# A change to a kernel

A Trainium2 kernel in raw Bass for eight cores. Each change is traced through the code before it is run; then its result is given, and at the end why.

## The inputs

From the reference program:

~~~python
D_MODEL = 1024
BATCH = 1
SEQ = 2048
DEPTH = 1
CHUNK = 64
HEAD_DIM = 64
N_HEADS_A = 8
KV_A = 2
GROUP_A = N_HEADS_A // KV_A
WINDOW = 128
WINDOW_CHUNKS = WINDOW // CHUNK
N_HEADS_B = 8
Q_BLOCK = 128
WIDTH_A = N_HEADS_A * HEAD_DIM
WIDTH_B = N_HEADS_B * HEAD_DIM
MIX_WIDTH = WIDTH_A + WIDTH_B
D_FF = ((8 * D_MODEL + 3 * 256 - 1) // (3 * 256)) * 256
SPLITS = (WIDTH_A, KV_A * HEAD_DIM, KV_A * HEAD_DIM, WIDTH_B, WIDTH_B, WIDTH_B, N_HEADS_B)
IN_COLS = sum(SPLITS)
EPS = 1e-6
ATTN_SCALE = HEAD_DIM ** -0.5
NEG_INF = -1e30
kernel_name = 'hybrid_swa_sink_fox_adaln_block'
_drawn_inputs = setup_inputs
def setup_inputs(seed: int = 0) -> dict:
    key = jax.random.key(seed)
    ks = jax.random.split(key, 16)
    nrm = jax.random.normal
    D = D_MODEL
    return {
        'x': nrm(ks[0], (BATCH, SEQ, D), jnp.float32),
        'c': nrm(ks[1], (BATCH, D), jnp.float32),
        'w_ada': nrm(ks[2], (DEPTH, D, 6 * D), jnp.float32) * D ** -0.5,
        'b_ada': 0.02 * nrm(ks[3], (DEPTH, 6 * D), jnp.float32),
        'g_norm_mix': 1.0 + 0.02 * nrm(ks[4], (DEPTH, D), jnp.float32),
        'w_in': nrm(ks[5], (DEPTH, D, IN_COLS), jnp.float32) * D ** -0.5,
        'b_forget': jax.random.uniform(ks[6], (DEPTH, N_HEADS_B), jnp.float32, 1.0, 4.0),
        'sinks': 0.5 * nrm(ks[7], (DEPTH, N_HEADS_A), jnp.float32),
        'g_grp_a': 1.0 + 0.02 * nrm(ks[8], (DEPTH, WIDTH_A), jnp.float32),
        'g_grp_b': 1.0 + 0.02 * nrm(ks[9], (DEPTH, WIDTH_B), jnp.float32),
        'w_out': nrm(ks[10], (DEPTH, MIX_WIDTH, D), jnp.float32) * MIX_WIDTH ** -0.5,
        'g_norm_ffn': 1.0 + 0.02 * nrm(ks[11], (DEPTH, D), jnp.float32),
        'w_gate_up': nrm(ks[12], (DEPTH, D, 2 * D_FF), jnp.float32) * D ** -0.5,
        'w_down': nrm(ks[13], (DEPTH, D_FF, D), jnp.float32) * D_FF ** -0.5,
        'g_final': 1.0 + 0.02 * nrm(ks[14], (D,), jnp.float32),
    }
def setup_inputs(seed=0):
    import zlib
    import numpy as np
    out = dict(_drawn_inputs(seed))
    spreads = {}
    factors = {'g_norm_mix': 4.794,
     'sinks': 8.0,
     'g_grp_a': 7.115,
     'g_grp_b': 7.728,
     'g_norm_ffn': 4.846,
     'g_final': 2.917}
    for name, (base, spread) in spreads.items():
        noise = np.random.default_rng([zlib.crc32(name.encode()), seed]).standard_normal(out[name].shape)
        drawn = base * np.exp(spread * noise) if base else spread * noise
        out[name] = __import__('jax').numpy.asarray(drawn.astype(out[name].dtype))
    for name, factor in factors.items():
        out[name] = (out[name] * factor).astype(out[name].dtype)
    return out
~~~

## The kernel

This version passes the check below. Parts that the changes do not touch are left out, as marked.

~~~python
from contextlib import ExitStack
import concourse.bass as bass
from concourse import mybir
from concourse.alu_op_type import AluOpType as ALU
F32 = mybir.dt.float32
F32R = mybir.dt.float32r
ACT = mybir.ActivationFunctionType
AXX = mybir.AxisListType.X
CORES = 8
P = 128
D = 1024
S = 2048
HD = 64
HA, KVA, HB = 8, 2, 8
# ... lines 15 to 17 left out
EPS = 1e-6
SCALE = HD ** -0.5
INV_SCALE = 8.0
NEG = -1e30
DT = D // P
# ... lines 23 to 29 left out
OWN = 2 * P
GROUP = 4 * P
HALF = 2 * P
NG = S // GROUP
NPAIR = HB // 2
# ... lines 35 to 37 left out
V_BADA, V_GMIX, V_GFFN, V_GGRP = 0, 16, 24, 32
V_ROWS = 40
RAW, MISC = 3, 3
# ... lines 41 to 48 left out
        self.ones = self.sbuf("ones", [P, P])
        self.eps = self.sbuf("eps", [P, 1])
        self.cols = self.sbuf("cols", [P, V_ROWS])
        self.mod = self.sbuf("mod", [P, 48])
        self.c_act = self.sbuf("c_act", [P, DT])
        self.a_mix = self.sbuf("a_mix", [P, DT])
# ... lines 55 to 71 left out
class Plan:
    TILES_V = 6
    def __init__(self):
# ... lines 75 to 81 left out
        tick = {job: n for n, job in enumerate(self.dense)}
        base = [tick["v", g, 0, 0] for g in range(NG)]
        self.base = base
        self.units = [("a", 0, j, s) for j in range(4) for s in range(2)]
        at = [tick["va", 1] + u for u in range(8)]
# ... lines 87 to 131 left out
        NT = max(max(c_at), len(self.dense) - 1) + 2
        extra = {n: [] for n in range(NT)}
        loads = {n: [] for n in range(NT)}
        place = 0
        for n in range(3, len(U)):
            place = max(place, self.w_free[n] + 1)
            extra[place].append(("w", n))
            if n + RAW < len(U):
                loads[place + 1].append(("raw", n + RAW))
# ... lines 141 to 153 stand in the diff
            for i in range(4):
                extra[h32 + i].append(("h32", n, i))
            for i in range(2):
                extra[hl + i].append(("hl", n, i))
            if n + 2 < self.NH:
                loads[hl + 3].append(("x", n + 2))
        self.slot_free = {3: tick["va", 2], 4: tick["q", 7]}
# ... lines 161 to 176 stand in the diff
        self.gates_at = {base[g] + 6: g for g in range(NG)}
        for g in range(NG):
            extra[base[g] + 4].append(("fd", g))
            loads[base[g] + 6].append(("nf", g))
        for u, (kind, g, p, s) in enumerate(self.units):
# ... lines 182 to 187 left out
        for v, first in enumerate((base[0] + 9, base[1] + 3, base[2] + 8, base[3] + 2)):
            for i in range(DT):
                n = v * DT + i
                extra[first + i].append(("lp", n))
                if n + MISC < NLATE:
                    loads[first + i + 1].append(("late_in", n + MISC))
            self.late_sum_at[first + DT] = v
# ... lines 195 to 201 stand in the diff
        out = []
        for k in range(NT):
            if 0 < k <= len(self.dense):
                out.append(("ev", k - 1))
# ... lines 206 to 220 left out
        self.items = out
        self.acc = ["tab", "scale", "shift", ("shift_end", 0), ("shift_end", 1)]
        for item in out:
# ... lines 224 to 237 left out
        self.A = {job: n for n, job in enumerate(self.acc)}
def stage_mix(k, d, y, gate_row, ahead, base):
    nc = k.nc
    plan = Plan()
    A, NU, units, dense = plan.A, plan.NU, plan.units, plan.dense
    NACC = 3
    NSLOT = 3
    N_ADA, ADA_RING = 2 * DT, 10
    top = [base]
    def at(name, shape, dt=F32, offset=None):
        size = 4
        for n in shape[1:]:
            size *= n
        if offset is None:
            offset = top[0]
            top[0] = -(-(offset + size) // 32) * 32
        return nc.alloc_sbuf_tensor_at(name, shape, dt, offset=offset)
    xs = [at(f"x_half{s}", [P, DT, HALF]) for s in range(2)]
# ... lines 256 to 261 stand in the diff
        h_lo.append(at(f"h_lo{s}", [P, DT, HALF], F32R))
    halo_hi = at("halo_hi", [P, DT, P], F32R, offset=h_at + 2 * DT * HALF * 4)
    halo_lo = at("halo_lo", [P, DT, P], F32R, offset=h_at + 2 * DT * HALF * 4 + DT * P * 4)
    q_b = at("q_b", [P, NPAIR, 2, OWN], F32R)
    acc0 = at("ada_sum", [P, 2 * D], offset=top[0])
    bias = [at(f"bias{s}", [P, 2, GROUP]) for s in range(3)]
# ... lines 268 to 289 left out
    lsoft = at("forget_soft", [P, HB, 4])
    before = at("forget_before", [P, HB, 4])
    total = at("forget_total", [P, HB])
    del8 = at("forget_step", [P, NG, HB])
# ... lines 294 to 300 stand in the diff
    with ExitStack() as st:
        acc = k.banks("p_acc", NACC, st)
        sc = k.banks("p_sc", 2, st)
# ... lines 304 to 310 stand in the diff
    ada_in, raw_in, x_in, st_in = k.sems("ada_in", ADA_RING), k.sems("raw_in", RAW), k.sems("x_in", 2), k.sems("st_in", MISC)
    bias_in, rr_in, late_in = k.sems("bias_in", 3), k.sems("rr_in", 2), k.sems("late_in", MISC)
    LAST_ST = plan.stats[-1][0] + 4
    a_view = d["w_ada"].rearrange("o (p t) n -> p (o t) n", t=DT)
    hi_jobs = [n for n, job in enumerate(plan.acc) if job[0] in ("q", "ka", "va", "v", "k")]
# ... lines 316 to 321 stand in the diff
            return halo_hi, halo_lo, w
        return h_hi[slot], h_lo[slot], w
    def rr_part(n):
        kind, g, w, slot = plan.halves[n]
# ... lines 326 to 350 left out
    def job_out(job, bank):
        if job[0] == "q":
            dst = q_a if job[1] < 4 else q_b
# ... lines 354 to 364 left out
        cols = slice(x * HALF, (x + 1) * HALF)
# ... lines 366 to 370 left out
    def readers_done(eng, job):
        if job[0] == "k" and (job[1] or job[2] >= 2):
            g, p = (job[1], job[2] - 2) if job[2] >= 2 else (job[1] - 1, job[2] + 2)
            eng.wait_ge(E["s_done"], max(u for u, unit in enumerate(units) if unit[0:3] == ("b", g, p)) + 1)
# ... lines 375 to 382 left out
    with nc.Block() as block:
        @block.sync
        def _(sp):
            def load_x(n):
                kind, g, w, _ = plan.halves[n]
                src = d["x_halo"] if kind == "halo" else d["x_half"][0 if kind == "own" else n - 1]
                if n >= 2:
                    if n - 2 < plan.FAST:
                        sp.wait_ge(E["lo_f"], (n - 1) * DT)
                    else:
                        sp.wait_ge(E["h_lo_slow"], 2 * slow_index(n - 2) + 2)
                sp.dma_start(xs[n % 2][:, :, 0:w], src.rearrange("p (t n) -> p t n", t=DT)).then_inc(x_in[n % 2], 16)
# ... lines 395 to 401 stand in the diff
                sp.dma_start(raw[n % RAW][:, 0:DT * unit_width(n)], raw_src(n)).then_inc(raw_in[n % RAW], 16)
            def load_ada(s):
                if s >= ADA_RING:
                    sp.wait_ge(E["ada_acc"], s - ADA_RING + 1)
# ... lines 406 to 420 stand in the diff
                    sp.wait_ge(E["scaled"], 4 * DT)
                elif g == 4:
                    sp.wait_ge(E["t1"], 2)
                src = d["rs_rows"][g, 0:n, :].rearrange("n p -> (n p)").partition_broadcast(P)
                sp.dma_start(rr[g % 2][:, 0:n * P], src).then_inc(rr_in[g % 2], 16)
            def load_late(n):
                v, t = divmod(n, DT)
                if n >= MISC:
                    sp.wait_ge(E["late_acc"], n - MISC + 1)
                col = plan.LATE[v] * D
                sp.dma_start(misc[n % MISC][:, :], a_view[:, t, col:col + D]).then_inc(late_in[n % MISC], 16)
            def load_bias(u):
# ... lines 433 to 435 left out
                if kind == "a":
                    src, dst = d["band"][s, j], bias[u % 3][:, :, 0:2 * P]
                else:
                    src, dst = d["nf_rows"][g, 2 * j:2 * j + 2, :].partition_broadcast(P), bias[u % 3][:, :, :]
# ... lines 440 to 487 stand in the diff
                elif item[0] == "rsave":
                    save_rstd(item[1])
                elif item[0] == "rload":
                    load_rstd(item[1])
# ... lines 492 to 504 left out
                elif item[0] == "late0" or item[0] == "late1" and item[1] < 3:
# ... lines 506 to 508 left out
                    sp.dma_start(late[0:1, :], d["b_ada"][:, col:col + D]).then_inc(E["late_in_row"], 16)
                    if v == 0:
                        sp.wait_ge(E["sq_done"], LAST_ST)
                        for n in range(MISC):
                            load_late(n)
            sp.wait_ge(E["h_lo_slow"], 2 * (plan.NH - plan.FAST))
            sp.dma_start(ahead.raw0[:, 0:KG * D].rearrange("p (t c) -> p t c", c=D),
# ... lines 516 to 522 stand in the diff
                nc.gpsimd.tensor_tensor(w_lo[:, slot, :, 0:w], raw_part(n), f32(w_hi[:, slot, :, 0:w]), ALU.subtract)\
                  .then_inc(E["w_lo"], 1)
            for n in range(3):
                low_w(n)
            for item in plan.items:
                if item[0] == "w":
                    low_w(item[1])
                elif item[0] == "t1":
# ... lines 531 to 537 stand in the diff
                    _, n, i = item
                    hh, hl, w = h_parts(n)
                    rows = slice(i * DT // 2, (i + 1) * DT // 2)
                    pool.wait_ge(E["h_hi_slow"], 2 * slow_index(n) + i + 1)
                    nc.gpsimd.tensor_tensor(hl[:, rows, :], xs[n % 2][:, rows, :], f32(hh[:, rows, :]), ALU.subtract)\
                      .then_inc(E["h_lo_slow"], 1)
                elif item[0] == "mk":
                    u = item[1]
                    pool.wait_ge(bias_in[u % 3], load_count(u, 3))
                    pool.wait_ge(E["mask_in"], 16 * (units[u][1] + 1))
                    nc.gpsimd.tensor_tensor(bias[u % 3][:, :, :], bias[u % 3][:, :, :],
                                            mask[:, :].unsqueeze(1).to_broadcast([P, 2, GROUP]), ALU.add).then_inc(E["masked"], 1)
                elif item[0] == "late0" or item[0] == "late1" and item[1] < 3:
# ... lines 551 to 553 left out
                    else:
                        last = ("l", v - 1, 0 if plan.LATE[v - 1] in (3, 4) else 1)
                        pool.wait_ge(E["job_free"], A[last] + 1)
                    nc.gpsimd.memset(late[:, :], 0.0).then_inc(E["late_cleared"], 1)
        @block.tensor
        def _(pe):
            def bank_of(n):
                if n >= NACC:
                    pe.wait_ge(E["job_free"], n - NACC + 1)
                return acc[n % NACC]
            def columns(n, w, count):
                bank = bank_of(n)
                for i in range(count):
                    last = nc.tensor.matmul(bank[:, i:i + 1], w[:, i * P:(i + 1) * P], k.ones[:, 0:1], start=True, stop=True)
# ... lines 568 to 579 stand in the diff
            columns(A["shift"], acc0[:, 0:D], DT)
            pe.wait_ge(ada_in[(N_ADA - 1) % ADA_RING], load_count(N_ADA - 1, ADA_RING))
            for part in range(2):
                bank = bank_of(A["shift_end", part])
# ... lines 584 to 586 left out
                last.then_inc(E["job_done"], 1)
# ... lines 588 to 593 left out
            def job(tick):
# ... lines 595 to 610 left out
                elif job[0] == "va":
# ... lines 612 to 614 left out
                    cols = slice(i * P, (i + 1) * P)
                    hh, hl = (own_hi[:, :, cols], own_lo[:, :, cols]) if i < 2 else (halo_hi[:, :, :], halo_lo[:, :, :])
# ... lines 617 to 619 left out
                elif job[0] == "v":
                    _, g, pn, b = job
                    hh, hl, n_half = group_half(g, b // 2)
# ... lines 623 to 626 left out
                    cols = slice(b % 2 * P, (b % 2 + 1) * P)
# ... lines 628 to 631 left out
                else:
                    _, g, p, x = job
                    hh, hl, n_half = group_half(g, x)
# ... lines 635 to 641 left out
            def scores(u):
# ... lines 643 to 645 left out
                cols = slice(s * P, (s + 1) * P)
                if kind == "a":
                    pe.wait_ge(E["job_free"], max(A["q", j], A["ka",]) + 1)
                    for i, (qp, kp) in enumerate(((0, 0), (0, 1), (1, 0))):
                        for hd in range(2):
                            rows = slice(hd * HD, (hd + 1) * HD)
                            keys = k_a[rows, kp, :].rearrange("p (b c) -> p b c", c=P)[:, s::2 - s, :]
                            last = nc.tensor.matmul(sc[hd][:, 0:2 * P], q_a[rows, j, qp, cols], keys, start=i == 0, stop=i == 2)
                else:
                    pe.wait_ge(E["job_free"], max(A["q", 4 + j], A["k", g, j, 1]) + 1)
                    for i, (qp, kp) in enumerate(((0, 0), (0, 1), (1, 0))):
                        for hd in range(2):
                            rows = slice(hd * HD, (hd + 1) * HD)
# ... lines 659 to 661 left out
            def transposes(q):
                u, hd = plan.pieces[q]
                if units[u][0] == "a":
                    pe.wait_ge(E["e_done"], 2 * u + 2)
                    src = [prob[u % 2][:, i // 2, i % 2 * P:(i % 2 + 1) * P] for i in range(4)]
                else:
                    pe.wait_ge(E["e_done"], 2 * u + hd + 1)
                    src = [prob[u % 2][:, hd, i * P:(i + 1) * P] for i in range(4)]
# ... lines 670 to 708 left out
                nc.tensor.matmul(bank[:, P:P + HB], k.ones[:, :], total[:, :], start=True, stop=True).then_inc(E["job_done"], 1)
# ... lines 710 to 718 left out
            for item in plan.items:
                if item[0] == "job":
                    job(item[1])
                elif item[0] == "rt":
                    rows_of_rstd(item[1], bank_of(A["rt", item[1]])).then_inc(E["job_done"], 1)
# ... lines 724 to 736 left out
        def _(act):
            def square(b):
                act.wait_ge(st_in[b % MISC], load_count(b, MISC))
                nc.scalar.activation(misc[b % MISC][:, :], misc[b % MISC][:, :], ACT.Square, accum_out=ss[:, b:b + 1])\
# ... lines 741 to 749 stand in the diff
                act.wait_ge(raw_in[n % RAW], load_count(n, RAW))
                if plan.w_free[n] is not None:
                    act.wait_ge(E["job_done"], A[dense[plan.w_free[n]]] + 1)
                nc.scalar.activation(w_hi[:, slot, :, 0:w], raw_part(n), ACT.Copy).then_inc(E["w_hi"], 1)
            def high_fast(n, rows=range(DT)):
                hh, _, w = h_parts(n)
                if n in plan.slot_free:
                    act.wait_ge(E["job_done"], A[dense[plan.slot_free[n]]] + 1)
                for t in rows:
                    act.wait_ge(E["scaled"], n * DT + t + 1)
                    if n == 0:
                        act.wait_ge(E["job_free"], A["shift_end", t // (DT // 2)] + 1)
                    nc.scalar.activation(hh[:, t, 0:w], xs[n % 2][:, t, 0:w], ACT.Identity, bias=k.mod[:, t:t + 1])\
                       .then_inc(E["hi_f"], 1)
            nc.scalar.preload_act_table_set("silu_and_others")
# ... lines 765 to 782 stand in the diff
                elif item[0] == "rs":
                    root(item[1])
# ... lines 785 to 791 stand in the diff
                    for t in range(2 * i, 2 * i + 2):
                        last = nc.scalar.activation(xs[n % 2][:, t, :], xs[n % 2][:, t, :], ACT.Identity, bias=k.mod[:, t:t + 1],
                                                    scale=k.a_mix[:, t:t + 1])
                    last.then_inc(E["h32"], 1)
                elif item[0] == "hl":
                    _, n, i = item
                    rows = slice(i * DT // 2, (i + 1) * DT // 2)
                    act.wait_ge(E["h32"], 4 * (slow_index(n) + 1))
                    act.wait_ge(E["job_done"], A[dense[plan.slot_free[n]]] + 1)
                    nc.scalar.activation(h_parts(n)[0][:, rows, :], xs[n % 2][:, rows, :], ACT.Copy).then_inc(E["h_hi_slow"], 1)
                elif item[0] == "ev":
                    n = A[dense[item[1]]]
                    src, hi, _ = job_out(dense[item[1]], acc[n % NACC])
                    readers_done(act, dense[item[1]])
                    act.wait_ge(E["job_done"], n + 1)
                    nc.scalar.activation(hi, src, ACT.Copy).then_inc(E["job_hi"], 1)
# ... lines 808 to 814 left out
                elif item[0] == "exp":
# ... lines 816 to 819 left out
                    for hd in range(2):
                        nc.scalar.activation(prob[u % 2][:, hd, 0:w], prob[u % 2][:, hd, 0:w], ACT.Exp, bias=negm[:, u, hd:hd + 1],
                                             scale=SCALE, accum_out=dn[:, u, hd:hd + 1]).then_inc(E["e_done"], 1)
# ... lines 823 to 825 left out
                elif item[0] == "fa":
# ... lines 827 to 831 left out
                    nc.scalar.activation(lsoft[:, :, :], lsoft[:, :, :], ACT.Exp, scale=-1.0).then_inc(E["f_act"], 1)
                    act.wait_ge(E["f_act"], 3 * g + 2)
                    nc.scalar.activation(lsoft[:, :, :], lsoft[:, :, :], ACT.Ln, bias=1.0).then_inc(E["f_act"], 1)
        @block.vector
        def _(dve):
            smalls = [0]
            def small(instr):
                smalls[0] += 1
                instr.then_inc(E["small"], 1)
            def after_small():
                dve.wait_ge(E["small"], smalls[0])
            def variance(g):
                c0, n = plan.stats[g]
                dve.wait_ge(E["sq_done"], c0 + n)
                nc.vector.tensor_scalar(var[:, c0:c0 + n], ss[:, c0:c0 + n], 1.0 / D, EPS, ALU.mult, ALU.add).then_inc(E["v_set"], 1)
# ... lines 847 to 853 stand in the diff
                after_small()
                small(nc.vector.tensor_scalar(rt[:, c], rt[:, c], -0.5, 1.5, ALU.mult, ALU.add))
                after_small()
                nc.vector.tensor_tensor(rstd[:, c], rstd[:, c], rt[:, c], ALU.mult).then_inc(E["rs_done"], 1)
            def scale_rows(n, ts):
                w = h_parts(n)[2]
# ... lines 860 to 866 stand in the diff
            def low(n, t):
                hh, hl, w = h_parts(n)
                dve.wait_ge(E["hi_f"], n * DT + t + 1)
                nc.vector.scalar_tensor_tensor(hl[:, t, 0:w], xs[n % 2][:, t, 0:w], k.mod[:, t:t + 1], f32(hh[:, t, 0:w]),
                                               ALU.add, ALU.subtract).then_inc(E["lo_f"], 1)
            def h_fast(n, ts=range(DT)):
                for t in ts:
                    scale_rows(n, range(t, t + 1))
                    if t >= ts.start + 2:
                        low(n, t - 2)
                low(n, ts.stop - 2)
                low(n, ts.stop - 1)
            nc.vector.memset(k.ones[:, :], 1.0).then_inc(E["ones_set"], 1)
# ... lines 880 to 888 stand in the diff
                dve.wait_ge(ada_in[s % ADA_RING], load_count(s, ADA_RING))
                if s % DT == 0:
                    nc.vector.tensor_scalar(acc0[:, cols], ada[s % ADA_RING][:, :], k.c_act[:, 0:1], None, ALU.mult)\
                      .then_inc(E["ada_acc"], 1)
                else:
                    dve.wait_ge(E["ada_acc"], s)
                    nc.vector.scalar_tensor_tensor(acc0[:, cols], ada[s % ADA_RING][:, :], k.c_act[:, s % DT:s % DT + 1], acc0[:, cols],
                                                   ALU.mult, ALU.add).then_inc(E["ada_acc"], 1)
# ... lines 897 to 921 stand in the diff
                dve.wait_ge(E["job_free"], A["shift"] + 1)
                nc.vector.tensor_tensor(k.mod[:, cols], acc[n % NACC][:, cols], k.mod[:, cols], ALU.add).then_inc(E["job_free"], 1)
                dve.wait_ge(E["job_free"], n + 1)
# ... lines 925 to 932 stand in the diff
            def logits(u):
                kind, g, j, s = units[u]
# ... lines 935 to 941 stand in the diff
                    dve.wait_ge(E["job_free"], A["g", g - 1] + 1)
                    small(nc.vector.tensor_tensor(mo[:, u, :], m_run[:, s, hc], del8[:, g - 1, hc], ALU.add))
                    old = mo[:, u, :]
# ... lines 945 to 949 left out
                else:
                    dve.wait_ge(bias_in[u % 3], load_count(u, 3))
                dve.wait_ge(E["s_done"], u + 1)
                for hd in range(2):
                    last = nc.vector.tensor_tensor_reduce(out=prob[u % 2][:, hd, 0:w], in0=sc[hd][:, 0:w], in1=bias[u % 3][:, hd, 0:w],
                                                          scale=1.0, scalar=INV_SCALE * NEG * 4, op0=ALU.add, op1=ALU.max,
# ... lines 956 to 1004 left out
                    nc.vector.tensor_copy(both, bank[:, 0:2 * HD]).then_inc(E["job_free"], 1)
# ... lines 1006 to 1025 left out
            def forget(g):
                dve.wait_ge(E["f_act"], 3 * (g + 1))
                if g:
                    dve.wait_ge(E["job_done"], A["g", g - 1] + 1)
# ... lines 1030 to 1034 left out
                nc.vector.tensor_tensor(total[:, :], before[:, :, 3], lg[:, :, 3], ALU.add).then_inc(E["g_ready"], 1)
            def forget_bias(g):
                n = A["g", g]
                bank = acc[n % NACC]
                dve.wait_ge(E["job_done"], n + 1)
                if g:
                    dve.wait_ge(E["nf_saved"], 16 * g)
                nc.vector.tensor_scalar(nf_sb[:, :], bank[0:HB * 4, 0:P], -INV_SCALE, None, ALU.mult).then_inc(E["nf_ready"], 1)
                nc.vector.tensor_scalar(del8[:, g, :], bank[:, P:P + HB], INV_SCALE, None, ALU.mult).then_inc(E["job_free"], 1)
            for item in plan.items:
                if item[0] == "rs":
# ... lines 1046 to 1052 stand in the diff
                    keep_rows(g, acc[A["rt", g] % NACC]).then_inc(E["job_free"], 1)
                elif item[0] == "ev":
                    job = dense[item[1]]
                    n = A[job]
                    src, hi, lo = job_out(job, acc[n % NACC])
                    dve.wait_ge(E["job_hi"], HI[n] + 1)
                    if job[0] == "v" and job[2] == 0:
                        if job[3] == 0 and job[1]:
                            dve.wait_ge(E["job_done"], A["g", job[1] - 1] + 1)
                        nc.vector.tensor_tensor(lg[:, :, job[3]], acc[n % NACC][:, 4 * HD:4 * HD + HB], b_f[:, :], ALU.add)\
                          .then_inc(E["logit_ready"], 1)
                    nc.vector.tensor_sub(lo, src, f32(hi)).then_inc(E["job_free"], 1)
# ... lines 1065 to 1095 left out
                        nc.vector.tensor_copy(k.mod[:, vec * DT:(vec + 1) * DT], acc[n % NACC][:, 0:DT]).then_inc(E["job_free"], 1)
# ... lines 1097 to 1107 left out
def stage_output(k, d, y, gate_row, ahead):
# ... lines 1109 to 1111 left out
    NT = OWN // P
    HW = D // 2
# ... lines 1114 to 1126 left out
    QT = 4
    with ExitStack() as st:
# ... lines 1129 to 1141 left out
        ssq, root, inv = (k.sbuf("o_" + n, [P, 2 * NT], F32, st) for n in ("ssq", "root", "inv"))
        bank = k.banks("o_bank", NBANK, st)
        tp = k.banks("o_tp", 2, st)
        h_tmp = [bank[2 * NT + s][:, :].rearrange("p (t q) -> p t q", q=P) for s in range(2)]
        x_in, g_in = k.sem("o_x_in"), k.sem("o_g_in")
# ... lines 1147 to 1161 left out
        def part(tensor, n):
            _, size, w = panel_in(n)
# ... lines 1164 to 1169 left out
        def low_share(n, share):
            w = panel_in(n)[2]
            cut = w * DVE_SHARE // 8
            cols = slice(cut, w) if share else slice(0, cut)
# ... lines 1174 to 1176 left out
        GROUPS = DT // QT
        TX, TA = NT * GROUPS, 2 * NT * GROUPS
# ... lines 1179 to 1181 left out
        with nc.Block() as block:
# ... lines 1183 to 1380 left out
            def _(dve):
# ... lines 1382 to 1396 left out
                def low_y(e):
                    i, rows, _ = group(e)
                    dve.wait_ge(S_["t_hi"], e + 1)
                    for q, t in enumerate(range(rows.start, rows.stop)):
                        cols = slice(i * P, (i + 1) * P)
# ... lines 1402 to 1410 left out
                def residual(i, gate, done, scaled, added):
                    for half in range(2):
                        n, cols = 2 * i + half, slice(half * HW, (half + 1) * HW)
# ... lines 1414 to 1417 left out
                def scaled_x(e):
                    _, rows, _ = group(e)
# ... lines 1420 to 1451 left out
                for j, (c, w) in enumerate(ffn):
# ... lines 1453 to 1458 left out
                    for i in range(NT):
# ... lines 1460 to 1462 left out
                        nc.vector.tensor_tensor(gated[j % 2][:, i, 0:w], bank[m % NBANK][:, 0:w], gated[j % 2][:, i, 0:w],
                                                ALU.mult).then_inc(S_["gated"], 1)
# ... lines 1465 to 1469 left out
                for i in range(NT):
                    residual(i, gate_row[1], S_["down"], S_["scaled"], S_["x2"])
                    dve.wait_ge(S_["f_root"], i + 1)
                    nc.vector.reciprocal(inv[:, i:i + 1], root[:, i:i + 1]).then_inc(S_["f_inv"], 1)
# ... lines 1474 to 1480 stand in the diff
        d[name] = nc.dram_tensor(name, shape, F32, kind="Internal").ap()
    with ExitStack() as stack:
        k = Core(nc, stack)
        y = k.sbuf("y", [P, 2, D], F32, stack)
        base = nc.sbuf_base
# ... lines 1486 to 1492 left out
def _core_constants(core):
    import numpy as np
    own = _own(core)
# ... lines 1496 to 1504 left out
        at = np.arange(2 * P)[None, :]
# ... lines 1506 to 1518 left out
def _panels(w):
    import numpy as np
    head = lambda at, h: np.arange(at + h * HD, at + (h + 1) * HD)
    cols = [np.concatenate([head(QA0, j), head(QA0, j + NPAIR)]) for j in range(NPAIR)]
# ... lines 1523 to 1526 left out
    first = np.concatenate([np.arange(VB0, VB0 + 2 * P), np.arange(FG0, FG0 + HB)])
    lay = lambda c: w[:, c].reshape(DT, P, len(c)).transpose(1, 0, 2).reshape(P, DT * len(c))
    return {"w_pan": np.stack([lay(c) for c in cols]), "w_v01": np.stack([lay(first[0:WU]), lay(first[WU:])])}
def kernel(**inputs):
    import numpy as np
    import concourse.bacc as bacc
# ... lines 1533 to 1539 stand in the diff
    shared.update(_panels(np.asarray(inputs["w_in"])[0]))
    lay = lambda rows: rows.T.reshape(DT, P, len(rows)).transpose(1, 0, 2).reshape(P, DT * len(rows))
    in_maps = []
# ... lines 1543 to 1549 stand in the diff
    nc = bacc.Bacc("TRN2", target_bir_lowering=False, num_devices=1)
    d = {n[3:]: nc.dram_tensor(n, a.shape, mybir.dt.from_np(a.dtype), kind="ExternalInput").ap()
         for n, a in in_maps[0].items()}
    d["out"] = nc.dram_tensor("out", (OWN, D), F32, kind="ExternalOutput").ap()
# ... lines 1554 to 1559 left out
~~~

## The check

Each version is built for the chip and then run in the instruction-level simulator with its race detector on. The run must end, and the outputs must be finite and agree with the reference within bounds. A version can fail by a data race, a semaphore race, a deadlock, NaN or inf, wrong values, a read of memory that it has not written, or a refusal by the build. The simulator fills memory that was never written with NaN and refuses most reads of bytes that still belong to an earlier tile.

## Change 1, to the kernel above

~~~diff
--- before.py
+++ after.py
@@ -141,13 +141,12 @@
         self.halves = [("own", 0, OWN, 2), ("halo", 0, P, 1)] + [("g", g, HALF, (2 * g + i) % 3) for g in range(NG) for i in range(2)]
         self.NH = len(self.halves)
         self.FAST = 4
-        for i in range(4):
-            extra[4 + i].append(("hf", 2, i))
-            extra[tick["va", 2] + 1 + i].append(("hf", 3, i))
-        own_free = tick["q", 7]
-        loads[tick["va", 2] + 1].append(("x", 4))
-        loads[own_free + 1].append(("x", 5))
-        for n, (t1, h32, hl) in {4: (own_free - 1, own_free, own_free + 4), 5: (base[0] + 5, base[0] + 6, base[0] + 15),
+        for i in range(2):
+            extra[9 + i].append(("hf", 2, i))
+            extra[11 + i].append(("hf", 3, i))
+        loads[11].append(("x", 4))
+        loads[13].append(("x", 5))
+        for n, (t1, h32, hl) in {4: (base[0] + 3, base[0] + 5, base[0] + 9), 5: (base[0] + 6, base[0] + 9, base[0] + 15),
                                  6: (base[0] + 8, base[0] + 10, base[1]), 7: (base[1] + 3, base[1] + 4, base[1] + 15),
                                  8: (base[1] + 5, base[1] + 8, base[2]), 9: (base[2] + 2, base[2] + 3, base[2] + 15)}.items():
             extra[t1].append(("t1", n))
@@ -161,16 +160,15 @@
         for n in range(5, self.NH):
             hs = n - 2
             self.slot_free[n] = tick["k", (hs - 3) // 2, 3, (hs - 3) % 2]
-        self.stats = [(0, 3)] + [(3 + 4 * g, 4) for g in range(NG)]
-        for g, first in {2: 2, 3: 6, 4: base[0]}.items():
+        self.stats = [None] + [(4 * g, 4) for g in range(NG)]
+        for g, first in {1: 1, 2: 5, 3: 10, 4: base[0] + 2}.items():
             for i in range(4):
                 b = self.stats[g][0] + i
                 extra[first + i].append(("sq", b))
                 if b + MISC < self.stats[-1][0] + 4:
                     loads[first + i + 1].append(("st", b + MISC))
             extra[first + 4].append(("rs", g))
-        extra[0].append(("rs", 1))
-        self.rt_at = {2: 1, 8: 2, 12: 3, base[0] + 7: 4}
+        self.rt_at = {7: 1, 11: 2, base[0] + 4: 3, base[0] + 8: 4}
         for t, g in self.rt_at.items():
             loads[t].append(("rsave", g))
             loads[t + 1].append(("rload", g))
@@ -195,7 +193,7 @@
             extra[first + DT].append(("late1", v))
         for u in range(self.NU):
             kind, g = self.units[u][0:2]
-            when = at[u - 3] + 1 if u >= 3 else 0
+            when = at[u - 3] + 1 if u >= 3 else 4
             if kind == "b":
                 when = max(when, base[g] + 6)
             loads[when].append(("bias", u))
@@ -256,6 +254,9 @@
     rr = [at(f"rstd_rows{s}", [P, GROUP]) for s in range(2)]
     misc = [at(f"tokens{s}", [P, D]) for s in range(MISC)]
     h_at = top[0]
+    own_sq = at("own_squares", [P, DT, OWN], offset=h_at)
+    halo_sq = at("halo_squares", [P, DT, P], offset=h_at + DT * OWN * 4)
+    own_var, own_tmp = (at("own_" + n, [P, OWN + P], offset=h_at + s * (OWN + P) * 4) for s, n in enumerate(("var", "tmp")))
     h_hi, h_lo = [], []
     for s in range(3):
         h_hi.append(at(f"h_hi{s}", [P, DT, HALF], F32R))
@@ -294,7 +295,7 @@
     b_f = at("b_forget", [P, HB])
     sink8 = at("sink8", [P, NPAIR, 2])
     c_col = at("c_col", [P, DT])
-    ss, var, rstd, rt = (at("stat_" + n, [P, 20]) for n in ("sum", "var", "rstd", "tmp"))
+    ss, var, rstd, rt = (at("stat_" + n, [P, 16]) for n in ("sum", "var", "rstd", "tmp"))
     mx, mo, negm, diff, alpha, dn = (at("at_" + n, [P, NU, 2]) for n in ("max", "old", "neg", "diff", "alpha", "den"))
     m_run, den_run, dtmp, rden = (at("run_" + n, [P, 2, HB]) for n in ("max", "den", "tmp", "inv"))
     assert top[0] <= 229368, top[0]
@@ -304,7 +305,7 @@
         tp = k.banks("p_tp", 2, st)
         o = k.banks("p_o", 1, st)[0]
     one = lambda names: {n: k.sem(n) for n in names.split()}
-    E = one("c_in consts_in c_ready ones_set ada_acc mod_ready rt_done rs_ready "
+    E = one("c_in consts_in c_ready eps_set ones_set ada_acc mod_ready own_sq own_sum own_mean own_log own_root "
             "job_done job_hi job_free s_done l_done m_ready d_ready e_done alpha_ready t_done h_done lo_done p_done r_done "
             "w_hi w_lo small scaled hi_f lo_f t1 h32 h_hi_slow h_lo_slow sq_done v_set r_set rs_done ln_done rs_saved "
             "f_act logit_ready g_ready nf_ready nf_saved mask_in masked late_in_row late_cleared late_acc late_saved late_ready")
@@ -316,6 +317,7 @@
     HI = {n: i for i, n in enumerate(hi_jobs)}
     slow_index = lambda n: n - plan.FAST
     load_count = lambda n, ring: (n // ring + 1) * 16
+    rr_count = lambda g: (g + 1) // 2 * 16
     def h_parts(n):
         kind, g, w, slot = plan.halves[n]
         if kind == "halo":
@@ -395,7 +397,7 @@
             def load_st(b):
                 if b >= MISC:
                     sp.wait_ge(E["sq_done"], b - MISC + 1)
-                sp.dma_start(misc[b % MISC][:, :], d["x_tok"][b * P:(b + 1) * P, :]).then_inc(st_in[b % MISC], 16)
+                sp.dma_start(misc[b % MISC][:, :], d["x_tok"][OWN + b * P:OWN + (b + 1) * P, :]).then_inc(st_in[b % MISC], 16)
             def load_raw(n):
                 if n >= RAW:
                     sp.wait_ge(E["w_lo"], n - RAW + 1)
@@ -406,15 +408,12 @@
                 col = D if s < DT else 0
                 sp.dma_start(ada[s % ADA_RING][:, :], a_view[:, s % DT, col:col + D]).then_inc(ada_in[s % ADA_RING], 16)
             def save_rstd(g):
-                if g < 1:
-                    sp.wait_ge(E["rs_ready"], 1)
-                else:
-                    sp.wait_ge(E["job_free"], A["rt", g] + 1)
+                sp.wait_ge(E["job_free"], A["rt", g] + 1)
                 n = plan.stats[g][1]
                 sp.dma_start(d["rs_rows"][g, 0:n, :], rs_sb[0:n, :]).then_inc(E["rs_saved"], 16)
             def load_rstd(g):
                 n = plan.stats[g][1]
-                sp.wait_ge(E["rs_saved"], 16 * (g + 1))
+                sp.wait_ge(E["rs_saved"], 16 * g)
                 if g == 2:
                     sp.wait_ge(E["scaled"], 2 * DT)
                 elif g == 3:
@@ -440,48 +439,33 @@
                     sp.wait_ge(E["nf_saved"], 16 * (g + 1))
                 sp.dma_start(dst, src).then_inc(bias_in[u % 3], 16)
             consts = [(upto[:, :], d["upto"]), (halves[:, :], d["halves"]),
-                      (b_f[:, :], d["b_forget"].to_broadcast([P, HB])),
-                      (sink8[:, :, :].rearrange("p j h -> p (j h)"), d["sinks"].to_broadcast([P, HA]))]
+                      (b_f[:, :], d["forget_rows"]), (sink8[:, :, :].rearrange("p j h -> p (j h)"), d["sink_rows"])]
             sp.dma_start(c_col[:, :], d["c"].rearrange("o (p t) -> p (o t)", t=DT)).then_inc(E["c_in"], 16)
-            load_ada(0)
+            load_x(0)
+            load_x(1)
             sp.dma_start(table[:, :], d["vectors"]).then_inc(E["consts_in"], 16)
             sp.dma_start(k.ident[:, :], d["ident"]).then_inc(E["consts_in"], 16)
-            for s in range(1, 5):
+            for s in range(N_ADA - 2):
                 load_ada(s)
-            for b in range(3):
+            load_raw(0)
+            load_ada(N_ADA - 2)
+            load_raw(1)
+            load_ada(N_ADA - 1)
+            load_raw(2)
+            for b in range(2):
                 load_st(b)
-            for s in range(5, 11):
-                load_ada(s)
-            load_x(0)
-            load_ada(11)
-            load_raw(0)
-            load_ada(12)
-            load_ada(13)
-            load_raw(1)
-            save_rstd(0)
-            load_ada(14)
-            load_rstd(0)
-            load_ada(15)
-            load_raw(2)
-            load_x(1)
+            load_raw(3)
+            load_st(2)
             for dst, src in consts:
                 sp.dma_start(dst, src).then_inc(E["consts_in"], 16)
-            load_st(3)
-            load_st(4)
-            load_raw(3)
-            load_st(5)
             load_raw(4)
             load_x(2)
-            load_st(6)
             load_raw(5)
-            load_st(7)
-            load_st(8)
             load_x(3)
-            load_st(9)
             for item in plan.items:
                 if item[0] == "x" and item[1] >= 4:
                     load_x(item[1])
-                elif item[0] == "st" and item[1] >= 10:
+                elif item[0] == "st":
                     load_st(item[1])
                 elif item[0] == "raw" and item[1] >= 6:
                     load_raw(item[1])
@@ -516,7 +500,7 @@
                          d["w_out"].rearrange("o (t p) n -> p (o t) n", p=P)[:, 0:KG, :]).then_inc(ahead.raw_in, 16)
         @block.gpsimd
         def _(pool):
-            nc.gpsimd.memset(k.eps[:, :], EPS)
+            nc.gpsimd.memset(k.eps[:, :], EPS).then_inc(E["eps_set"], 1)
             def low_w(n):
                 slot, w = plan.wunits[n][1], unit_width(n)
                 pool.wait_ge(E["w_hi"], n + 1)
@@ -531,7 +515,7 @@
                     n = item[1]
                     rows, g = rr_part(n)
                     pool.wait_ge(x_in[n % 2], load_count(n, 2))
-                    pool.wait_ge(rr_in[g % 2], load_count(g, 2))
+                    pool.wait_ge(rr_in[g % 2], rr_count(g))
                     nc.gpsimd.tensor_tensor(xs[n % 2][:, :, :], xs[n % 2][:, :, :],
                                             rows.unsqueeze(1).to_broadcast([P, DT, HALF]), ALU.mult).then_inc(E["t1"], 1)
                 elif item[0] == "hl":
@@ -568,12 +552,12 @@
                 last.then_inc(E["job_done"], 1)
             def rows_of_rstd(g, bank):
                 c0, n = plan.stats[g]
-                pe.wait_ge(E["rs_done"], g + 1)
+                pe.wait_ge(E["rs_done"], g)
                 return nc.tensor.transpose(bank[0:n, 0:P], rstd[:, c0:c0 + n], k.ident[:, :])
             pe.wait_ge(E["consts_in"], 16 * 2)
             nc.tensor.transpose(acc[0][:, 0:V_ROWS], table[:, :], k.ident[0:V_ROWS, 0:V_ROWS]).then_inc(E["job_done"], 1)
-            pe.wait_ge(E["rs_done"], 1)
-            rows_of_rstd(0, tp[0]).then_inc(E["rt_done"], 1)
+            pe.wait_ge(E["own_sum"], 2)
+            nc.tensor.matmul(tp[0][:, 0:OWN + P], k.ones[:, :], rr[1][:, 0:OWN + P], start=True, stop=True).then_inc(E["own_mean"], 1)
             pe.wait_ge(E["ada_acc"], DT)
             columns(A["scale"], acc0[:, D:2 * D], DT)
             pe.wait_ge(E["ada_acc"], N_ADA - 1)
@@ -741,9 +725,9 @@
                    .then_inc(E["sq_done"], 1)
             def root(g):
                 c0, n = plan.stats[g]
-                act.wait_ge(E["v_set"], g + 1)
+                act.wait_ge(E["v_set"], g)
                 nc.scalar.activation(rt[:, c0:c0 + n], var[:, c0:c0 + n], ACT.Ln).then_inc(E["ln_done"], 1)
-                act.wait_ge(E["ln_done"], g + 1)
+                act.wait_ge(E["ln_done"], g)
                 nc.scalar.activation(rstd[:, c0:c0 + n], rt[:, c0:c0 + n], ACT.Exp, scale=-0.5).then_inc(E["r_set"], 1)
             def high_w(n):
                 slot, w = plan.wunits[n][1], unit_width(n)
@@ -765,18 +749,20 @@
             act.wait_ge(E["c_in"], 16)
             nc.scalar.activation(k.c_act[:, :], c_col[:, :], ACT.Silu).then_inc(E["c_ready"], 1)
             nc.scalar.preload_act_table_set("natural_log_exp_and_others")
-            for b in range(3):
-                square(b)
-            root(0)
+            for n, (dst, w) in enumerate(((own_sq, OWN), (halo_sq, P))):
+                act.wait_ge(x_in[n], 16)
+                nc.scalar.activation(dst[:, :, :], xs[n][:, :, 0:w], ACT.Square).then_inc(E["own_sq"], 1)
+            act.wait_ge(E["own_mean"], 1)
+            act.wait_ge(E["eps_set"], 1)
+            nc.scalar.activation(rr[0][:, 0:OWN + P], tp[0][:, 0:OWN + P], ACT.Ln, bias=k.eps[:, 0:1], scale=1.0 / D)\
+               .then_inc(E["own_log"], 1)
+            act.wait_ge(E["own_log"], 1)
+            nc.scalar.activation(rr[0][:, 0:OWN + P], rr[0][:, 0:OWN + P], ACT.Exp, scale=-0.5).then_inc(E["own_root"], 1)
             high_w(0)
             high_w(1)
+            high_fast(0)
             high_w(2)
-            high_fast(0)
-            square(3)
-            square(4)
             high_fast(1)
-            square(5)
-            square(6)
             for item in plan.items:
                 if item[0] == "sq":
                     square(item[1])
@@ -785,7 +771,7 @@
                 elif item[0] == "w":
                     high_w(item[1])
                 elif item[0] == "hf":
-                    high_fast(item[1], range(2 * item[2], 2 * item[2] + 2))
+                    high_fast(item[1], range(4 * item[2], 4 * item[2] + 4))
                 elif item[0] == "h32":
                     _, n, i = item
                     act.wait_ge(E["t1"], slow_index(n) + 1)
@@ -847,7 +833,7 @@
             def newton(g):
                 c0, n = plan.stats[g]
                 c = slice(c0, c0 + n)
-                dve.wait_ge(E["r_set"], g + 1)
+                dve.wait_ge(E["r_set"], g)
                 small(nc.vector.tensor_tensor(rt[:, c], rstd[:, c], rstd[:, c], ALU.mult))
                 after_small()
                 small(nc.vector.tensor_tensor(rt[:, c], rt[:, c], var[:, c], ALU.mult))
@@ -860,7 +846,8 @@
                 rows, g = rr_part(n)
                 x = xs[n % 2]
                 dve.wait_ge(x_in[n % 2], load_count(n, 2))
-                dve.wait_ge(rr_in[g % 2], load_count(g, 2))
+                if g:
+                    dve.wait_ge(rr_in[g % 2], rr_count(g))
                 for t in ts:
                     nc.vector.scalar_tensor_tensor(x[:, t, 0:w], x[:, t, 0:w], k.a_mix[:, t:t + 1], rows, ALU.mult, ALU.mult)\
                       .then_inc(E["scaled"], 1)
@@ -880,9 +867,32 @@
             small(nc.vector.memset(before[:, :, 0], 0.0))
             def keep_rows(g, bank):
                 n = plan.stats[g][1]
-                if g:
-                    dve.wait_ge(E["rs_saved"], 16 * g)
+                if g > 1:
+                    dve.wait_ge(E["rs_saved"], 16 * (g - 1))
                 return nc.vector.tensor_copy(rs_sb[0:n, :], bank[0:n, 0:P])
+            def own_rstd():
+                cols = slice(0, OWN + P)
+                mean, v, t, r = tp[0][:, cols], own_var[:, :], own_tmp[:, :], rr[0][:, cols]
+                dve.wait_ge(E["own_sum"], 2)
+                dve.wait_ge(E["own_root"], 1)
+                small(nc.vector.tensor_scalar(v, mean, 1.0 / D, EPS, ALU.mult, ALU.add))
+                small(nc.vector.tensor_tensor(t, r, r, ALU.mult))
+                after_small()
+                small(nc.vector.tensor_tensor(t, t, v, ALU.mult))
+                after_small()
+                small(nc.vector.tensor_scalar(t, t, -0.5, 1.5, ALU.mult, ALU.add))
+                after_small()
+                small(nc.vector.tensor_tensor(r, r, t, ALU.mult))
+            def scale_vector():
+                dve.wait_ge(E["job_free"], 1)
+                dve.wait_ge(E["job_done"], A["scale"] + 1)
+                nc.vector.tensor_tensor(k.mod[:, DT:2 * DT], acc[A["scale"] % NACC][:, 0:DT],
+                                        k.cols[:, V_BADA + DT:V_BADA + 2 * DT], ALU.add).then_inc(E["job_free"], 1)
+                dve.wait_ge(E["job_free"], A["scale"] + 1)
+                nc.vector.scalar_tensor_tensor(k.a_mix[:, :], k.mod[:, DT:2 * DT], 1.0, k.cols[:, V_GMIX:V_GMIX + DT],
+                                               ALU.add, ALU.mult).then_inc(E["mod_ready"], 1)
+                dve.wait_ge(E["mod_ready"], 1)
+                after_small()
             dve.wait_ge(E["c_ready"], 1)
             for s in range(N_ADA - 1):
                 cols = slice(D, 2 * D) if s < DT else slice(0, D)
@@ -897,25 +907,19 @@
                 if s == 1:
                     dve.wait_ge(E["job_done"], 1)
                     nc.vector.tensor_copy(k.cols[:, :], acc[0][:, 0:V_ROWS]).then_inc(E["job_free"], 1)
+                elif s == 2:
+                    for n, (src, cols) in enumerate(((own_sq, slice(0, OWN)), (halo_sq, slice(OWN, OWN + P)))):
+                        dve.wait_ge(E["own_sq"], n + 1)
+                        nc.vector.reduce_sum(rr[1][:, cols], src[:, :, :].rearrange("p t q -> p q t"), AXX).then_inc(E["own_sum"], 1)
                 elif s == 5:
-                    variance(0)
-                elif s == 6:
-                    newton(0)
-                elif s == 7:
-                    dve.wait_ge(E["rt_done"], 1)
-                    keep_rows(0, tp[0]).then_inc(E["rs_ready"], 1)
-            dve.wait_ge(E["job_free"], 1)
-            b_cols = k.cols[:, V_BADA:V_BADA + 2 * DT]
-            dve.wait_ge(E["job_done"], A["scale"] + 1)
-            nc.vector.tensor_tensor(k.mod[:, DT:2 * DT], acc[A["scale"] % NACC][:, 0:DT], b_cols[:, DT:2 * DT], ALU.add)\
+                    own_rstd()
+                elif s == DT + 2:
+                    scale_vector()
+                elif s > DT + 2:
+                    scale_rows(0, range(2 * (s - DT - 3), 2 * (s - DT - 2)))
+            dve.wait_ge(E["job_done"], A["shift"] + 1)
+            nc.vector.tensor_tensor(k.mod[:, 0:DT], acc[A["shift"] % NACC][:, 0:DT], k.cols[:, V_BADA:V_BADA + DT], ALU.add)\
               .then_inc(E["job_free"], 1)
-            dve.wait_ge(E["job_free"], A["scale"] + 1)
-            nc.vector.scalar_tensor_tensor(k.a_mix[:, :], k.mod[:, DT:2 * DT], 1.0, k.cols[:, V_GMIX:V_GMIX + DT], ALU.add, ALU.mult)\
-              .then_inc(E["mod_ready"], 1)
-            dve.wait_ge(E["mod_ready"], 1)
-            dve.wait_ge(E["job_done"], A["shift"] + 1)
-            nc.vector.tensor_tensor(k.mod[:, 0:DT], acc[A["shift"] % NACC][:, 0:DT], b_cols[:, 0:DT], ALU.add).then_inc(E["job_free"], 1)
-            scale_rows(0, range(DT))
             for part in range(2):
                 n, cols = A["shift_end", part], slice(part * DT // 2, (part + 1) * DT // 2)
                 dve.wait_ge(E["job_done"], n + 1)
@@ -925,8 +929,6 @@
                 for t in range(cols.start, cols.stop):
                     low(0, t)
             h_fast(1)
-            dve.wait_ge(E["consts_in"], 16 * 6)
-            small(nc.vector.tensor_scalar(sink8[:, :, :], sink8[:, :, :], INV_SCALE, None, ALU.mult))
             def head_cols(u):
                 kind, g, j, s = units[u]
                 return slice(2 * j, 2 * j + 2)
@@ -935,7 +937,12 @@
                 w = 2 * P if kind == "a" else GROUP
                 hc = head_cols(u)
                 old = None
+                if u == 0:
+                    dve.wait_ge(E["consts_in"], 16 * 6)
+                    small(nc.vector.tensor_scalar(sink8[:, :, :], sink8[:, :, :], INV_SCALE, None, ALU.mult))
                 if kind == "a":
+                    if u == 0:
+                        after_small()
                     old = sink8[:, j, :]
                 elif g:
                     after_small()
@@ -1046,7 +1053,7 @@
                     variance(item[1])
                     newton(item[1])
                 elif item[0] == "hf":
-                    h_fast(item[1], range(2 * item[2], 2 * item[2] + 2))
+                    h_fast(item[1], range(4 * item[2], 4 * item[2] + 4))
                 elif item[0] == "rt":
                     g = item[1]
                     dve.wait_ge(E["job_done"], A["rt", g] + 1)
@@ -1474,7 +1481,7 @@
                     dve.wait_ge(S_["f_inv"], i + 1)
                     nc.vector.scalar_tensor_tensor(xn[:, i, :], x1[:, i, :], inv[:, i:i + 1], g_fin[:, :], ALU.mult, ALU.mult)\
                       .then_inc(S_["out"], 1)
-_WEIGHTS = ["c", "w_ada", "b_ada", "b_forget", "w_out", "w_gate_up", "w_down", "g_final"]
+_WEIGHTS = ["c", "w_ada", "b_ada", "w_out", "w_gate_up", "w_down", "g_final"]
 def build(nc, d):
     d = dict(d)
     for name, shape in (("rs_rows", (5, 4, P)), ("nf_rows", (NG, HB, GROUP))):
@@ -1533,7 +1540,9 @@
     from concourse.bass_utils import run_bass_kernel_spmd as run
     x = np.asarray(inputs["x"])[0].reshape(NB, P, D)
     shared = {n: np.ascontiguousarray(inputs[n]) for n in _WEIGHTS}
-    shared["sinks"] = np.ascontiguousarray(np.asarray(inputs["sinks"]).reshape(1, 2, NPAIR).transpose(0, 2, 1).reshape(1, HA))
+    every = lambda row: np.broadcast_to(row.reshape(1, -1), (P, row.size))
+    shared["sink_rows"] = every(np.asarray(inputs["sinks"]).reshape(2, NPAIR).T)
+    shared["forget_rows"] = every(np.asarray(inputs["b_forget"]))
     shared["vectors"] = np.concatenate([np.asarray(inputs[n]).reshape(-1)[:2 * D].reshape(-1, P) for n in
                                         ("b_ada", "g_norm_mix", "g_norm_ffn", "g_grp_a", "g_grp_b")])
     shared.update(_constants())
@@ -1543,7 +1552,7 @@
     for core in range(CORES):
         own = _own(core)
         halo = np.concatenate([x[b - 1, CHUNK:] if b else np.zeros((CHUNK, D), x.dtype) for b in own])
-        rows = np.concatenate([x[own].reshape(OWN, D), halo, x.reshape(S, D)])
+        rows = np.concatenate([x[own].reshape(OWN, D), x.reshape(S, D)])
         x_half = np.stack([lay(x[own].reshape(OWN, D))] + [lay(part) for part in x.reshape(S // HALF, HALF, D)])
         arrays = dict(shared, x_tok=rows, x_half=x_half, x_halo=np.ascontiguousarray(lay(halo)), **_core_constants(core))
         in_maps.append({"in_" + n: np.ascontiguousarray(a) for n, a in arrays.items()})
~~~

### Trace

1. Hunks in order.
 - Plan: `hf` 2 and 3 move to ticks 9-12 in half-size steps. `x` loads 4 and 5 move to ticks 11 and 13. The (t1, h32, hl) ticks of halves 4 and 5 change; 6 to 9 stay.
 - `stats` drops the own entry (16 columns remain). `sq`, `rs`, `rt`, `st` and bias ticks move.
 - SBUF: `own_sq`, `halo_sq`, `own_var`, `own_tmp` overlay slot 0 of the h tiles.
 - Semaphores: `eps_set`, `own_sq`, `own_sum`, `own_mean`, `own_log`, `own_root` added; `rt_done`, `rs_ready` removed; `rr_count` added.
 - SP: `x_tok` offset, rstd save and load counts, a new prologue order, constants already broadcast by the host.
 - Pool: `eps_set`, `rr_count`. PE: a ones matmul into `tp[0]`. ACT: squares, Ln and Exp for own and halo. DVE: `own_rstd`, `scale_vector`, early `scale_rows(0)`, the sink scaling moved into `logits(0)`.
 - Host: names and `rows`.

2. Overlay. `own_sq` takes h_at to +8192, `halo_sq` +8192 to +12288; slot 1 (halo) starts at +16384, slot 2 (own) at +32768. Slot 0 belongs first to half 2. Its first write, `high_fast(2)`, waits `scaled >= 17`, posted by DVE after the reductions and `own_rstd`. `own_var` overwrites squares only after `dve.wait_ge(E["own_sum"], 2)`. No early overwrite here.

3. Own rstd chain. ACT squares after `x_in[n] >= 16`; DVE reduces at s = 2 into `rr[1][:, 0:384]`; PE waits `own_sum >= 2` and writes 384 fp32 = 1536 bytes in one `tp[0]` bank. ACT waits `own_mean` and `eps_set`, runs Ln, waits `own_log`, runs Exp. DVE reads `tp[0]` only after `own_root`, so the two engines do not read the bank together. The scale 1/D on a sum of all 1024 squares is the mean. The last `small` write of `rr[0]` is covered by `after_small()` in `scale_vector` before `scale_rows(0)`.

4. Could PE's `consts_in >= 32` be met by the later constants, now that `save_rstd(0)` is gone? `load_ada(12)` waits `ada_acc >= 3`. DVE's s = 2 increment follows its s = 1 `job_done >= 1`, which PE posts after that wait. The four other constants are issued later still, so the count cannot be borrowed.

5. Counts for rstd groups. `rr_count`: g = 1, 2, 3, 4 give 16, 16, 32, 32. `rr_in[1]` receives g = 1 and 3, `rr_in[0]` receives 2 and 4, so these match. `rs_saved` gives 16g after save g; `v_set`, `r_set`, `rs_done` reach g for g = 1..4. All agree.

6. Token squares. Blocks 0-2 are loaded in the prologue; `st` items give 3..15, each after `sq_done >= b - 2`. Sixteen blocks, `LAST_ST` = 12 + 4 = 16. Rows reach 256 + 2048 = 2304, the new `x_tok` height. Group 1: squares at ticks 1-4, `rs` 5, `rt` 7, load 8, first use by `hf` 2 at 9. That is consistent.

7. Sink scaling and `b_f`. `logits(0)` waits `consts_in >= 96`, scales, then `after_small()` before use. The job list is left out, so the exact tick of `("va", 1)` against base[0] is not on the page; nothing printed places `b_f`'s first read earlier.

8. Now the slow halves. Write B = base[0]. The new entries are half 4: `(base[0] + 3, base[0] + 5, base[0] + 9)` and half 5: `(base[0] + 6, base[0] + 9, base[0] + 15)`; unchanged half 6: `(base[0] + 8, base[0] + 10, base[1])`. So `t1` 4 sits at B+3, `h32` 4 at B+5..B+8, `hl` 4 at B+9 and B+10. `loads[hl + 3].append(("x", n + 2))` puts `x` 6 at B+12. But `t1` 6 stays at B+8. Question: can `t1` 6 run before x 6 is loaded?

9. Pool walks `plan.items`, built by `for k in range(NT)`, so the `t1` 6 item of tick B+8 precedes both `hl` 4 items. At `t1` 6 it executes `pool.wait_ge(x_in[n % 2], load_count(n, 2))`: `x_in[0] >= (6 // 2 + 1) * 16 = 64`. The loads counted on `x_in[0]` are halves 0, 2, 4, 6 (and 8). Halves 0, 2 and 4 give only 48, so half 6 must have landed.

10. SP issues `load_x(6)` at item B+12. There n - 2 = 4 is not below FAST = 4, so it executes `sp.wait_ge(E["h_lo_slow"], 2 * slow_index(n - 2) + 2)`, which is `h_lo_slow >= 2`. The only increments of `h_lo_slow` are Pool's `hl` subtractions. The first two are half 4's, at B+9 and B+10, behind Pool's own wait at B+8. Pool waits for SP's load; SP waits for Pool's later instructions. This is a cycle.

11. Could another event break it? `x_in[0]` is incremented only by `load_x` of even halves, and half 8's load comes after half 6's on SP. Moving the load item would not matter either, since its wait on `hl` 4 stands. In the earlier version `hl` 4 was at `own_free + 4` with own_free = tick of `("q", 7)`, a different anchor; now both ticks hang on B, and 9 > 8 whatever B is. Left-out lines 206-220 build ticks in order of k, so no unseen value of B changes the order.

12. The remaining entries: half 5's `t1` at B+6 needs x 5 (SP tick 13, `lo_f >= 32` from `hf` 3), which does not depend on the slow path. Half 7 needs x 7 at B+18, after `hl` 5 at B+15 and B+16; its `t1` is at base[1] + 3, and nothing printed makes that a second cycle.

13. Weighing. The new norm chain, its overlays and its counts close. The half 4 retiming puts `t1` 6 before `hl` 4 on the in-order Pool stream while x 6 needs `hl` 4, on every schedule. The Trainium skill's hang-debugging page names an unsatisfiable set of semaphore waits as a usual cause of a kernel-level hang. The forecast is that the run stops in a deadlock around tick B+8 to B+12, before any output is written.

Verdict before the run: it deadlocks (chance of passing: 4 in 100).

### Result

The version deadlocked.

~~~text
DeadlockException: Deadlock detected!
simulate(): machine quiescent with 8 timeline(s) still parked — deadlock:
  Core 0: DVE waits for PL, PL waits for SP, SP waits for DVE.
  Core 0: DVE is stuck at I-5357 (EventSemaphore, just before kernel.py:961): masked (Sem149) is 0 and must be >= 1. PL I-532 (TensorTensor, kernel.py:532) would add 1, but comes 4 instructions after I-526, where PL is stuck; 15 more instructions would add to it.
  Core 0: PL is stuck at I-526 (EventSemaphore, just before kernel.py:519): x_in0 (Sem168) is 48 and must be >= 64. SP I-298 (DMACopy, kernel.py:396) would add 16, but comes 3 instructions after I-293, where SP is stuck; 1 more instruction would add to it.
  Core 0: SP is stuck at I-293 (DMACopy, kernel.py:430): late_acc (Sem152) is 1 and must be >= 2. DVE I-5365 (TensorScalarPtr, kernel.py:1095) would add 1, but comes 8 instructions after I-5357, where DVE is stuck; 30 more instructions would add to it.
  Core 0: ACT is stuck at I-4247 (Activation, kernel.py:779): t1 (Sem133) is 2 and must be >= 3. PL I-527 (TensorTensor, kernel.py:519) would add 1, but comes 1 instruction after I-526, where PL is stuck; 3 more instructions would add to it.
  Core 0: PE is stuck at I-1618 (EventSemaphore, just before kernel.py:676): lo_done (Sem124) is 9 and must be >= 10. DVE I-5369 (TensorTensor, kernel.py:1075) would add 1, but comes 10 instructions after I-5357, where DVE is stuck; 46 more instructions would add to it.
~~~

## Trying a fix

Steps 8 to 10 found it: PL I-526, `x_in0` 48 against 64, is `t1` 6. SP's and DVE's waits close the printed cycle before `load_x(6)`. A repair must put load 6 before `t1` 6; the one below also stops `h32` 5 and 6 interleaving.

~~~diff
--- before.py
+++ after.py
@@ -147,6 +147,6 @@
         loads[11].append(("x", 4))
         loads[13].append(("x", 5))
-        for n, (t1, h32, hl) in {4: (base[0] + 3, base[0] + 5, base[0] + 9), 5: (base[0] + 6, base[0] + 9, base[0] + 15),
-                                 6: (base[0] + 8, base[0] + 10, base[1]), 7: (base[1] + 3, base[1] + 4, base[1] + 15),
+        for n, (t1, h32, hl) in {4: (base[0] + 3, base[0] + 4, base[0] + 8), 5: (base[0] + 6, base[0] + 9, base[0] + 15),
+                                 6: (base[0] + 12, base[0] + 13, base[1] + 1), 7: (base[1] + 3, base[1] + 4, base[1] + 15),
                                  8: (base[1] + 5, base[1] + 8, base[2]), 9: (base[2] + 2, base[2] + 3, base[2] + 15)}.items():
             extra[t1].append(("t1", n))
~~~

`hl` 4 runs at base[0] + 8 and + 9, load 6 at + 11 and `t1` 6 at + 12. `h32` 6 follows all of `h32` 5. Load 8 moves to base[1] + 4, still before its `t1` at base[1] + 5. The order assumes that base[1] is likely base[0] + 16, from left-out lines. A race later in the kernel, hidden by the deadlock, is the main remaining risk. Chance of passing: 77 in 100.

The patched version passed the check.

The passing run confirms that the retimed rows 4 and 6 cure the deadlock, in the simulator only, since the patched version was not run on a chip. It gives up part of the timing: `t1` 6 moves from base[0] + 8 to + 12, and `hl` 6 one tick later. That `h32` 6 ends before `hl` 6 rests on a guess at left-out lines, base[1] = base[0] + 16. No run tested the end of the interleaving alone.

## Why change 1 failed

The rule comes from the code: no increment that a wait needs may depend, directly or through other engines, on an instruction that sits behind that wait in its own engine's stream. Before the change `hl` 4 stood at `own_free + 4`, hence `x` 6 at `own_free + 7`, early enough for that kernel to pass. A chip would hang too.

The trace in hindsight. The forecast was right, and steps 8 to 10 decided it. Two wordings are false. Step 1 says `hf` 2 and 3 run "in half-size steps"; each step grew from two tiles to four, and there are two steps where there were four. Step 10 says SP "executes `sp.wait_ge(E["h_lo_slow"], 2 * slow_index(n - 2) + 2)`"; in the failing run SP never reached it, parked at `load_late(4)`, the `late_in` item of tick B+11. The reported loop therefore runs through DVE's `masked`, which the trace did not follow. The trace's own loop is real in the code but lies one tick later; both hang on `t1` 6 at B+8.

Step 12 passes over the `h32` items: half 5's at B+9 to B+12 interleave with half 6's at B+10 to B+13. The eighth `h32` increment then comes before half 5's last one, so the wait for 8 in `hl` 5 does not cover it. The patched version separates the two, but no run showed this as a fault.

Step 7 left open whether `b_f`'s first read, in the printed `ev` branch, comes after `logits(0)`, since the job list is left out; the message does not name it. The patched version passed with the norm chain of steps 2 to 6 as the change wrote it, and with half 7's row, which neither the change nor the patch touched.

To carry over. When a schedule table is retimed, compute for each buffer the tick of its last reader, its reload and the next user's wait, and check that no engine meets that wait before an instruction the reload depends on, directly or through another engine.
